# A change to a kernel

A Trainium2 kernel in Tile. Each change is traced through the code before it is run; then its result is given, and at the end why.

## The inputs

From the reference program:

~~~python
D_MODEL = 1024
BATCH = 1
SEQ = 512
DEPTH = 2
N_MIXERS = 3
N_SSD_LAYERS = (DEPTH + 2) // N_MIXERS
N_S5_LAYERS = (DEPTH + 1) // N_MIXERS
N_DSA_LAYERS = DEPTH // N_MIXERS
NORM_EPS = 1e-6
FFN_DIM = 2816
SSD_INNER = 2 * D_MODEL
SSD_HEAD_DIM = 64
SSD_HEADS = SSD_INNER // SSD_HEAD_DIM
SSD_GROUPS = 8
SSD_HEADS_PER_GROUP = SSD_HEADS // SSD_GROUPS
SSD_STATE = 128
SSD_CONV = 4
SSD_CONV_DIM = SSD_INNER + 2 * SSD_GROUPS * SSD_STATE
SSD_PROJ = SSD_INNER + SSD_CONV_DIM + SSD_HEADS
SCAN_CHUNK_MAX = 256
S5_GROUP_WIDTH = 16
S5_GROUPS = D_MODEL // S5_GROUP_WIDTH
S5_STATE = 64
ATTN_HEADS = 16
ATTN_HEAD_DIM = D_MODEL // ATTN_HEADS
IDX_HEADS = 8
IDX_DIM = 64
TOPK_MAX = 256
QUERY_BLOCK = 128
ROPE_THETA = 10000.0
DSA_Q = ATTN_HEADS * ATTN_HEAD_DIM
DSA_PROJ = DSA_SPLITS[-1] + IDX_HEADS
kernel_name = "hybrid_ssd_s5_dsa_macaron"
~~~

The reference program's inputs, by name, type and shape:

~~~text
x: float32 [1, 512, 1024]
ffn1_norm: float32 [2, 1024]
ffn1_w_in: float32 [2, 1024, 5632]
ffn1_w_out: float32 [2, 2816, 1024]
mix_norm: float32 [2, 1024]
ffn2_norm: float32 [2, 1024]
ffn2_w_in: float32 [2, 1024, 5632]
ffn2_w_out: float32 [2, 2816, 1024]
ssd_in_proj: float32 [1, 1024, 6176]
ssd_conv_w: float32 [1, 4, 4096]
ssd_conv_b: float32 [1, 4096]
ssd_dt_bias: float32 [1, 32]
ssd_a_log: float32 [1, 32]
ssd_d: float32 [1, 32]
ssd_gate_norm: float32 [1, 2048]
ssd_out_proj: float32 [1, 2048, 1024]
s5_b_re: float32 [1, 64, 64, 16]
s5_b_im: float32 [1, 64, 64, 16]
s5_c_re: float32 [1, 64, 16, 64]
s5_c_im: float32 [1, 64, 16, 64]
s5_lam_re: float32 [1, 64, 64]
s5_lam_im: float32 [1, 64, 64]
s5_log_step: float32 [1, 64]
s5_d: float32 [1, 1024]
s5_glu_w: float32 [1, 1024, 2048]
s5_glu_b: float32 [1, 2048]
dsa_in_proj: float32 [0, 1024, 1736]
dsa_out_proj: float32 [0, 1024, 1024]
final_norm: float32 [1024]
~~~

## The kernel

This version passes the check below. Parts that the changes do not touch are left out, as marked.

~~~python
import math
from contextlib import ExitStack
import concourse.bass as bass
import concourse.tile as tile
from concourse import mybir
from concourse.masks import make_identity
from concourse._compat import with_exitstack
F32 = mybir.dt.float32
F32R = mybir.dt.float32r
I32 = mybir.dt.int32
AF = mybir.ActivationFunctionType
OP = mybir.AluOpType
AX = mybir.AxisListType
T = 512
D = 1024
KD = 8
FF = 2816
FT = 22
FH = 11
NG = 8
EPS = 1e-6
MAGIC = 12582912.0
MAN = {mybir.EngineType.PE}
STAGES = ["f1_0", "ssd", "f2_0", "f1_1", "s5", "f2_1"]
@with_exitstack
def trunk_kernel(ctx, tc, x, ffn1_norm, ffn1_w_in, ffn1_w_out, mix_norm, ffn2_norm, ffn2_w_in, ffn2_w_out,
# ... lines 27 to 30 left out
    V, S, G, PE = nc.vector, nc.scalar, nc.gpsimd, nc.tensor
    const = ctx.enter_context(tc.tile_pool(name="const", bufs=1))
    wpool = ctx.enter_context(tc.tile_pool(name="wpool", bufs=3))
    hpool = ctx.enter_context(tc.tile_pool(name="hpool", bufs=8))
    work = ctx.enter_context(tc.tile_pool(name="work", bufs=2))
    psum = ctx.enter_context(tc.tile_pool(name="psum", bufs=4, space=bass.MemoryType.PSUM))
    dram = ctx.enter_context(tc.tile_pool(name="dram", bufs=1, space=bass.MemoryType.DRAM))
    def mm_ps():
        return psum.tile([128, 512], F32, tag="mm", name="mm", bufs=4)
    def aux_ps():
        return psum.tile([128, 512], F32, tag="aux", name="aux", bufs=4)
    def rows_ap(src, r0, n, w=128):
        return bass.AP(tensor=src.tensor, offset=src.offset + r0 * w, ap=[[w, n], [1, w]])
    ident = const.tile([128, 128], F32, name="ident")
    G.memset(ident, 0.0)
    make_identity(nc, ident)
    identr = const.tile([128, 128], F32R, name="identr")
    V.tensor_copy(identr, ident)
    ones = const.tile([128, 128], F32, name="ones")
    V.memset(ones, 1.0)
    kmask = const.tile([128, 16], F32, name="kmask")
    V.tensor_reduce(kmask, ident.rearrange("p (k q) -> p k q", q=8), axis=AX.X, op=OP.add)
    qres = const.tile([128, 8], F32, name="qres")
    V.tensor_reduce(qres, ident.rearrange("p (k q) -> p q k", q=8), axis=AX.X, op=OP.add)
    qsel = const.tile([128, 128], F32, name="qsel")
    V.tensor_copy(qsel.rearrange("p (c q) -> p c q", q=8), qres[:, None, :].to_broadcast([128, 16, 8]))
    perm = const.tile([128, 128], F32, name="perm")
    V.tensor_copy(perm.rearrange("p (c q) -> p c q", q=8), ident.rearrange("p (q c) -> p c q", q=8))
    xT = [const.tile([128, T], F32, name=f"xT{d}") for d in range(KD)]
    xin_es = ExitStack()
    xin = xin_es.enter_context(tc.tile_pool(name="xin", bufs=1))
    xt4 = xin.tile([128, 4, D], F32, name="xt4")
# ... lines 63 to 65 left out
    vrow = [xin.tile([n, 128], F32, name=f"vrow{i}") for i, n in enumerate((104, 128, 18, 16))]
    cols = [const.tile([128, v.shape[0]], F32, name=f"cols{i}") for i, v in enumerate(vrow)]
    C = {"f1": (3, 0), "cw": (1, 0), "sd": (2, 0), "dtb": (2, 16), "al": (2, 17)}
    def cols_of(i):
        n = vrow[i].shape[0]
        p = aux_ps()
        PE.transpose(p[:, :n], vrow[i], ident[0:n, 0:n])
        V.tensor_copy(cols[i], p[:, :n])
# ... lines 74 to 82 left out
    sdr = xin.tile([16, 2], F32, name="sdr")
# ... lines 84 to 88 left out
    def col(nm, j=0, n=1):
        i, r0 = C[nm]
        return cols[i][:, r0 + j:r0 + j + n]
    def newton_rsqrt(ps4, n, scale):
        v = work.tile([128, 16], F32, name="nw_v")[:, :n]
        hv = work.tile([128, 16], F32, name="nw_h")[:, :n]
        y = work.tile([128, 16], F32, name="nw_y")[:, :n]
        a = work.tile([128, 16], F32, name="nw_a")[:, :n]
        V.tensor_scalar(v, ps4, scale, EPS, op0=OP.mult, op1=OP.add)
        V.tensor_scalar(hv, v, -0.5, None, op0=OP.mult)
        V.tensor_scalar(a.bitcast(I32), v.bitcast(I32), 1, None, op0=OP.logical_shift_right)
        V.tensor_scalar(y.bitcast(I32), a.bitcast(I32), -1, 0x5f3759df, op0=OP.mult, op1=OP.add)
        for _ in range(3):
# ... lines 102 to 104 left out
        return y
    def compact_sum(accs, p=None, first=True, last=True):
        p = p or aux_ps()
        for i, acc in enumerate(accs):
            for c in range(4):
                for q in range(4):
                    PE.matmul(p[q * 32:(q + 1) * 32, c:c + 1], acc[:, c * 128 + q * 32:c * 128 + q * 32 + 32],
                              ones[:, 0:1], start=first and i == 0 and c == 0, stop=last and i == len(accs) - 1,
                              skip_group_check=True)
        return p
    def bcast_rows(y4):
        p = aux_ps()
        for c in range(4):
            PE.transpose(p[:, c * 128:(c + 1) * 128], y4[:, c:c + 1].to_broadcast([128, 128]), ident)
        return p
    class Prep:
        def __init__(self, kind, gain, sink=None):
            self.kind, self.gain, self.sink = kind, gain, sink
            self.H, self.L = [None] * KD, [None] * KD
            self.acc = None
        def square(self, d):
            sq = work.tile([128, T], F32, name="sq")
            S.activation(sq, xT[d], AF.Square)
            if d == 0:
                self.acc = work.tile([128, T], F32, name="acc", bufs=1)
                V.tensor_copy(self.acc, sq)
            elif d < KD - 1:
                V.tensor_tensor(self.acc, self.acc, sq, op=OP.add)
            else:
                self.ps = compact_sum([self.acc, sq])
        def take(self, d):
            g = col(self.gain[0], self.gain[1] + d)
            if self.kind == "hilo":
                h = hpool.tile([128, T], F32R, name="hH")
                S.activation(h, xT[d], AF.Copy, scale=g)
                lo = hpool.tile([128, T], F32R, name="hL")
                V.scalar_tensor_tensor(lo, xT[d], g, h.bitcast(F32), op0=OP.mult, op1=OP.subtract)
                self.H[d], self.L[d] = h, lo
                self.square(d)
            else:
                self.square(d)
                self.sink(d, g)
        def finish(self):
            self.y4 = newton_rsqrt(self.ps[:, 0:4], 4, 1.0 / D)
            if self.kind == "hilo":
                self.rbc = work.tile([128, T], F32, name="rbc")
                S.copy(self.rbc, bcast_rows(self.y4))
    def load_w(src, kt, eng=None):
        st = wpool.tile([128, KD, 128], F32, name="wst", bufs=4)[:, :kt]
        (eng or nc.sync).dma_start(st, src.rearrange("(k p) c -> p k c", p=128))
        return split_w(st, kt)
    def split_w(st, kt):
        hi = wpool.tile([128, KD, 128], F32R, name="whi", bufs=3)[:, :kt]
        S.copy(hi, st)
        lo = wpool.tile([128, KD, 128], F32R, name="wlo", bufs=3)[:, :kt]
        V.tensor_tensor(lo, st, hi.bitcast(F32), op=OP.subtract)
        return hi, lo
    def proj(ps, w, H, L, first=True, last=True):
        hi, lo = w
        n = len(H)
        for k in range(n):
            PE.matmul(ps, hi[:, k], H[k], start=first and k == 0, stop=False)
            PE.matmul(ps, hi[:, k], L[k], start=False, stop=False)
            PE.matmul(ps, lo[:, k], H[k], start=False, stop=last and k == n - 1)
    def ffn(pr, w_in, w_out, nxt, fill=()):
        fill = list(fill)
        def pop():
            if fill:
                fill.pop(0)()
        with tc.tile_pool(name="ffn", bufs=2) as fp:
            for half in range(2):
                AH, AL = [], []
                for f in range(half * FH, half * FH + FH):
                    pg, pu = mm_ps(), mm_ps()
                    wg = load_w(w_in[:, f * 128:(f + 1) * 128], KD)
                    proj(pg, wg, pr.H, pr.L)
                    wu = load_w(w_in[:, FF + f * 128:FF + (f + 1) * 128], KD)
                    proj(pu, wu, pr.H, pr.L)
                    gt = fp.tile([128, T], F32, name="gt")
                    V.tensor_tensor(gt, pg, pr.rbc, op=OP.mult)
                    sg = fp.tile([128, T], F32, name="sg")
                    S.activation(sg, gt, AF.Silu)
                    up = fp.tile([128, T], F32, name="up")
                    V.tensor_tensor(up, pu, pr.rbc, op=OP.mult)
                    V.tensor_tensor(up, up, sg, op=OP.mult)
                    ah = fp.tile([128, T], F32R, name="ah", bufs=FH)
                    S.copy(ah, up)
                    al = fp.tile([128, T], F32R, name="al", bufs=FH)
                    V.tensor_tensor(al, up, ah.bitcast(F32), op=OP.subtract)
                    AH.append(ah)
                    AL.append(al)
                    pop()
                f0 = half * FH * 128
                for d in range(KD):
                    po = mm_ps()
                    for a, b in ((0, 6), (6, FH)):
                        w = load_w(w_out[f0 + a * 128:f0 + b * 128, d * 128:(d + 1) * 128], b - a)
                        proj(po, w, AH[a:b], AL[a:b], first=a == 0, last=b == FH)
                    V.scalar_tensor_tensor(xT[d], po, 0.5, xT[d], op0=OP.mult, op1=OP.add)
                    if half == 1:
                        nxt.take(d)
                    pop()
            while fill:
                fill.pop(0)()
        nxt.finish()
    def ssd(pr, nxt):
        w_in, w_out = ssd_in_proj[0], ssd_out_proj[0]
        with ExitStack() as es:
            sc = es.enter_context(tc.tile_pool(name="ssdc", bufs=1))
            sp = es.enter_context(tc.tile_pool(name="ssd", bufs=2))
            wd = wpool.tile([128, KD, 128], F32, name="wst", bufs=4)
# ... lines 216 to 220 left out
            v = sp.tile([128, T], F32, name="y")
            V.tensor_tensor(v, pd, pr.rbc, op=OP.mult)
            V.tensor_scalar(v, v, col("dtb"), None, op0=OP.add)
            ax = sp.tile([128, T], F32, name="m")
            V.scalar_tensor_tensor(ax, v, -1.0, v, op0=OP.mult, op1=OP.max)
            ex = sp.tile([128, T], F32, name="m")
            S.activation(ex, ax, AF.Exp, scale=-1.0)
            w1 = sp.tile([128, T], F32, name="cv")
            V.tensor_scalar(w1, ex, 1.0, None, op0=OP.add)
            ln = sp.tile([128, T], F32, name="y")
            S.activation(ln, w1, AF.Ln)
            rw = sp.tile([128, T], F32, name="m")
# ... lines 233 to 235 left out
            dt = sp.tile([128, T], F32, name="m")
            V.scalar_tensor_tensor(dt, v, 0.0, ln, op0=OP.max, op1=OP.add)
            V.tensor_tensor(dt, dt, w1, op=OP.subtract)
            acol = sc.tile([128, 1], F32, name="acol")
            S.activation(acol, col("al"), AF.Exp)
            V.tensor_scalar(acol, acol, -1.0, None, op0=OP.mult)
            dA = sp.tile([128, T], F32, name="y")
            V.tensor_scalar(dA, dt, acol, None, op0=OP.mult)
            rst = sp.tile([128, 4, 128], F32, tag="cb", name="rst", bufs=1)
            V.memset(rst, 1.0)
            V.memset(rst[:, :, 0:1], 0.0)
            cs = sp.tile([128, T], F32, name="y")
            V.tensor_tensor_scan(cs, rst.rearrange("p a b -> p (a b)"), dA, 0.0, op0=OP.mult, op1=OP.add)
            cse = sc.tile([128, 4], F32, name="cse")
            V.tensor_copy(cse, cs[:, 127::128])
            ew = sp.tile([128, T], F32, name="cv")
# ... lines 252 to 254 left out
            dce = sc.tile([128, 4], F32, name="dce")
            S.activation(dce, cse, AF.Exp)
            pack = sp.tile([128, T], F32, name="m")
# ... lines 258 to 260 left out
            tok = sc.tile([128, 4, 128], F32, name="tok")
            cshl = sc.tile([128, T], F32R, name="cshl")
            S.copy(cshl, cs)
            V.tensor_tensor(cshl[32:64], cs[32:64], cshl[32:64].bitcast(F32), op=OP.subtract)
            sel = sc.tile([128, 32], F32R, name="sel")
# ... lines 266 to 268 left out
            mneg = sc.tile([128, 128], F32R, name="mneg")
            mf = sp.tile([128, 128], F32, name="mf", bufs=1)
# ... lines 271 to 274 left out
            dd = sp.tile([32, 4, 32], F32, name="dd", bufs=1)
            V.tensor_tensor(dd, ident[0:32, None, 0:32].to_broadcast([32, 4, 32]),
                            dce[0:32, :, None].to_broadcast([32, 4, 32]), op=OP.mult)
            decS = sc.tile([128, 4, 32], F32, name="decS")
            def dt_tok():
                ptk = aux_ps()
                for c in range(4):
                    PE.transpose(ptk[:, c * 128:(c + 1) * 128], pack[:, c * 128:(c + 1) * 128], ident)
                V.tensor_copy(tok.rearrange("p a b -> p (a b)"), ptk)
                pds = aux_ps()
                PE.matmul(pds[:, :128], ones[0:32], dd.rearrange("p a b -> p (a b)"), start=True, stop=True)
                V.tensor_copy(decS.rearrange("p a b -> p (a b)"), pds[:, :128])
            def conv(ct):
# ... lines 288 to 290 left out
                raw = sp.tile([128, T + 4], F32, name="raw")
                G.memset(raw[:, 0:4], 0.0)
                V.tensor_tensor(raw[:, 4:], p, pr.rbc, op=OP.mult)
                cv = sp.tile([128, T], F32, name="cv")
# ... lines 295 to 299 left out
            def silu(cv, ct, nm):
                o = sp.tile([128, T], F32, name=nm)
                S.activation(o, cv, AF.Silu, bias=col("cb", ct))
                return o
            YH, YL = [None] * 16, [None] * 16
            pend = []
            def pop():
                if pend:
                    pend.pop(0)()
            def out_rows(a, b, last=False):
                for d in range(KD):
                    po = mm_ps()
                    proj(po, load_w(w_out[a * 128:b * 128, d * 128:(d + 1) * 128], b - a), YH[a:b], YL[a:b])
                    V.tensor_tensor(xT[d], po, xT[d], op=OP.add)
                    if last:
                        nxt.take(d)
                    pop()
            def gate(ct, nm):
                p = mm_ps()
                proj(p, load_w(w_in[:, ct * 128:(ct + 1) * 128], KD), pr.H, pr.L)
                z = sp.tile([128, T], F32, name="cv")
                V.tensor_tensor(z, p, pr.rbc, op=OP.mult)
                sz = sp.tile([128, T], F32, name=nm)
                S.activation(sz, z, AF.Silu)
                return sz
            def scan(g, BT, CT, XS, SZ):
                st = {}
                def head():
# ... lines 328 to 331 left out
                    st["cb"] = sp.tile([128, T], F32, name="cb", bufs=1)
                    S.copy(st["cb"], pcb)
                    dtx = sp.tile([128, 4, 256], F32, name="dtx", bufs=1)
                    wx = sp.tile([128, 3, 256], F32, name="wx", bufs=1)
# ... lines 336 to 351 left out
                    btok = sp.tile([128, 384], F32, name="btok", bufs=1)
                    S.copy(btok, pbt[:, :384])
                    st["dtx"], st["wx"], st["bt"] = dtx, wx, btok
                def states():
                    SS = [None] * 4
# ... lines 357 to 360 left out
                    for c in range(3):
                        sn = sp.tile([128, 256], F32, name=f"st{c + 1}", bufs=1)
# ... lines 363 to 372 left out
                def decay(e):
                    M = []
                    for hh in range(2):
# ... lines 376 to 379 left out
                        m = sp.tile([128, T], F32, name="m")
# ... lines 381 to 386 left out
                def outp(e):
                    M = st["M", e]
                    selp = sp.tile([128, 2, 64], F32R, name="selp")
# ... lines 390 to 393 left out
                    ecs = sp.tile([128, T], F32, name="ecs")
# ... lines 395 to 407 left out
                    y = sp.tile([128, T], F32, name="y")
# ... lines 409 to 411 left out
                    sq = work.tile([128, T], F32, name="sq")
                    S.activation(sq, y, AF.Square)
                    st["y", e], st["sq", e] = y, sq
                def norm():
                    st["r"] = newton_rsqrt(compact_sum([st["sq", 0], st["sq", 1]])[:, 0:4], 4, 1.0 / 256)
                def final():
                    pb = bcast_rows(st["r"])
                    for e in range(2):
                        yn = st["y", e]
                        V.scalar_tensor_tensor(yn, yn, col("gn", 2 * g + e), pb, op0=OP.mult, op1=OP.mult)
                        yh = sp.tile([128, T], F32R, name="yh", bufs=8)
                        S.copy(yh, yn)
                        yl = sp.tile([128, T], F32R, name="yl", bufs=8)
                        V.tensor_tensor(yl, yn, yh.bitcast(F32), op=OP.subtract)
                        YH[2 * g + e], YL[2 * g + e] = yh, yl
                def both(*fs):
                    return lambda: [f() for f in fs]
# ... lines 429 to 432 left out
            for g in range(NG):
                BT = silu(conv(16 + g), 16 + g, "BT")
                pop()
                CT = silu(conv(24 + g), 24 + g, "CT")
                pop()
                XS, SZ = [], []
# ... lines 439 to 461 left out
    s5 = {}
    def s5_setup(pp, part):
        if part == 0:
            s5["H"] = dram.tile([128, 64, 128], F32, name="d_H")
            s5["P"] = dram.tile([128, 64, 256], F32, name="d_P")
            s5["t"] = [dram.tile([128, 2, 8, 64], F32, name=f"d_t{i}") for i in range(8)]
        d_H, d_P, d_t = s5["H"], s5["P"], s5["t"]
        st = {}
        def sm(nm, n=64):
            return pp.tile([128, n], F32, name="p_" + nm, bufs=1)
        def tt(o, a, b, op):
            V.tensor_tensor(o, a, b, op=op)
# ... lines 474 to 490 left out
        def load():
            st["step"] = sm("step")
            G.dma_start(st["step"], bass.AP(tensor=s5_log_step.tensor, offset=s5_log_step.offset, ap=[[0, 128], [1, 64]]))
            lrow = pp.tile([64, 2, 2, 64], F32, name="p_lrow", bufs=1)
# ... lines 495 to 503 left out
            sg = pp.tile([128, 2], F32, name="p_sg", bufs=1)
# ... lines 505 to 508 left out
        def load_bc(i):
            gs = slice(i * 8, i * 8 + 8)
            for nm, top, bot in (("B1", s5_b_re, s5_b_im), ("B2", s5_b_im, s5_b_re)):
                st[nm, i] = pp.tile([128, 8, 16], F32, name="p_" + nm, bufs=2)
# ... lines 513 to 515 left out
            crow = pp.tile([128, 3, 64], F32, name="p_crow", bufs=2)
# ... lines 517 to 521 left out
            st["C", i] = pp.tile([128, 2, 8, 16], F32, name="p_C", bufs=2)
            S.copy(st["C", i].rearrange("p a g c -> p (a g c)"), p[:, 0:256])
        def load_d():
            drow = pp.tile([64, 16], F32, name="p_drow", bufs=1)
# ... lines 526 to 528 left out
            dT = pp.tile([16, 64], F32, name="p_dT", bufs=1)
            V.tensor_copy(dT, p[0:16, 0:64])
            st["dT"] = dT
            zz = pp.tile([16, 112], F32, name="p_zz", bufs=1)
# ... lines 533 to 536 left out
        def lam():
# ... lines 538 to 565 left out
            PR = pp.tile([128, 9, 64], F32, name="p_PR", bufs=1)
            PI = pp.tile([128, 9, 64], F32, name="p_PI", bufs=1)
# ... lines 568 to 571 left out
            tA = pp.tile([128, 8, 64], F32, name="p_tA", bufs=1)
            def cmul(oR, oI, aR, aI, bR, bI, t_):
                tt(oR, aR, bR, OP.mult)
                tt(t_, aI, bI, OP.mult)
                tt(oR, oR, t_, OP.subtract)
                tt(oI, aR, bI, OP.mult)
                tt(t_, aI, bR, OP.mult)
                tt(oI, oI, t_, OP.add)
# ... lines 580 to 601 left out
            ER = pp.tile([128, 8, 64], F32, tag="p_w", name="p_ER", bufs=5)
            EI = pp.tile([128, 8, 64], F32, tag="p_w", name="p_EI", bufs=5)
            cmul(ER, EI, PR[:, 0:8], PI[:, 0:8], c0r[:, None, :].to_broadcast([128, 8, 64]),
                 c0i[:, None, :].to_broadcast([128, 8, 64]), tA)
            for nm, e in (("ER", ER), ("EI", EI)):
                st[nm] = pp.tile([128, 64, 8], F32, name="p_r" + nm, bufs=1)
# ... lines 608 to 612 left out
            s5["rho"] = const.tile([128, 64], F32, name="rho")
            V.tensor_copy(s5["rho"], ea)
            V.tensor_scalar(s, s, st["sg"][:, 0:1], None, op0=OP.mult)
            def usq(cc, ss):
                tt(t, cc, ss, OP.mult)
                tt(cc, cc, cc, OP.mult)
                tt(d1, ss, ss, OP.mult)
                tt(den, cc, d1, OP.add)
                tt(cc, cc, d1, OP.subtract)
                V.tensor_scalar(den, den, -1.0, 2.0, op0=OP.mult, op1=OP.add)
                tt(cc, cc, den, OP.mult)
                V.scalar_tensor_tensor(ss, t, 2.0, den, op0=OP.mult, op1=OP.mult)
            for _ in range(3):
                usq(c, s)
            UC = pp.tile([128, 6, 64], F32, name="p_UC", bufs=1)
            US = pp.tile([128, 2, 6, 64], F32, name="p_US", bufs=1)
# ... lines 629 to 635 left out
            V.tensor_scalar(PR.rearrange("p a b -> p (a b)"), PR.rearrange("p a b -> p (a b)"), st["sg"][:, 0:1], None, op0=OP.mult)
# ... lines 637 to 639 left out
        def tables(i):
            gs = slice(i * 8, i * 8 + 8)
            cs = pp.tile([128, 2, 8, 64], F32, name="p_cs", bufs=2)
            tb = pp.tile([128, 2, 8, 32], F32, name="p_tb", bufs=1)
# ... lines 644 to 657 left out
        def ops(i):
            gs = slice(i * 4, i * 4 + 4)
            Ht = pp.tile([128, 4, 16, 8], F32, tag="p_w", name="p_Ht", bufs=5)
            t2 = pp.tile([128, 4, 9, 16], F32, tag="p_w", name="p_t2", bufs=5)
            def bm(a, m):
                return a[:, :, gs].rearrange("p m g -> p g m")[:, :, :, None].to_broadcast([128, 4, m, 16])
            def bc(a, m):
                return a[:, :, None, :].to_broadcast([128, 4, m, 16])
            def be(a):
                return a[:, gs][:, :, None, :].to_broadcast([128, 4, 16, 8])
            def bb(a):
                return a[:, :, :, None].to_broadcast([128, 4, 16, 8])
# ... lines 670 to 678 left out
            G9 = pp.tile([128, 4, 9, 16], F32, tag="p_w", name="p_G9", bufs=5)
# ... lines 680 to 683 left out
        def ops_pe(i):
# ... lines 685 to 691 left out
            hs = pp.tile([128, 4, 128], F32, tag="p_w", name="p_hs", bufs=5)
# ... lines 693 to 698 left out
            if i % 2 == 0:
                st["ks"] = pp.tile([16, 8, 128], F32, name="p_ks", bufs=1)
# ... lines 701 to 711 left out
        def save():
            for nm in keep:
                s5[nm] = dram.tile(list(st[nm].shape), F32, name="d_" + nm)
                G.dma_start(s5[nm], st[nm])
        def restore():
            for nm, n in zip(keep, (576, 576, 512, 512)):
                t_ = pp.tile([128, n], F32, name="p_" + nm, bufs=1)
                v = s5[nm]
                st[nm] = t_.rearrange("p (a b) -> p a b", a=v.shape[1])
                nc.sync.dma_start(st[nm], v)
            load_d()
# ... lines 723 to 729 left out
    def s5_sink(d, g):
        hp = s5["up"].tile([128, 8, 64], F32, name="s5u")
        S.activation(hp.rearrange("p q k -> p k q"), xT[d].rearrange("p (k q) -> p k q", q=8), AF.Copy, scale=g)
        if "u" not in s5:
            s5["u"] = [dram.tile([128, 8, 64], F32, name=f"d_u{i}") for i in range(KD)]
            s5["y"] = [dram.tile([128, 8, 64], F32, name=f"d_y{i}") for i in range(KD)]
        nc.scalar.dma_start(s5["u"][d], hp)
    fl = lambda a: a.rearrange("p g k -> p (g k)")
    gs8 = lambda i: slice(i * 8, i * 8 + 8)
    s5_ops = {}
    def ops_for(i):
        if i not in s5_ops:
            sp = s5["op"]
            tb = sp.tile([128, 2, 8, 64], F32, name="tb", bufs=2)
            nc.sync.dma_start(tb, s5["t"][i])
            H = sp.tile([128, 8, 128], F32, name="opH", bufs=3)
            nc.sync.dma_start(H, s5["H"][:, gs8(i)])
            P_ = sp.tile([128, 8, 256], F32, name="opP", bufs=2)
            nc.sync.dma_start(P_, s5["P"][:, gs8(i)])
            s5_ops[i] = tb, H, P_
        return s5_ops[i]
    def s5_stage(pr, nxt):
        with ExitStack() as es:
            sp = es.enter_context(tc.tile_pool(name="s5", bufs=2))
            rm = sp.tile([128, 4, 16], F32, name="rm", bufs=1)
            V.tensor_tensor(rm, kmask[:, None, :].to_broadcast([128, 4, 16]),
                            pr.y4[:, :, None].to_broadcast([128, 4, 16]), op=OP.mult)
            p = aux_ps()
            PE.matmul(p[:, 0:64], qsel, rm.rearrange("p a b -> p (a b)"), start=True, stop=True)
            rL = sp.tile([128, 64], F32, name="rL", bufs=1)
            V.tensor_copy(rL, p[:, 0:64])
            NR = 2
            res = {}
            def glu_cols(j):
                c0 = (j % 2) * D + (j // 2) * 128
                return s5_glu_w[0, :, c0:c0 + 128]
            def res_w(j):
                st = wpool.tile([128, KD, 128], F32, name="wst", bufs=4)
                G.dma_start(st, glu_cols(j).rearrange("(k p) c -> p k c", p=128))
                hi = [hpool.tile([128, 4, 128], F32R, tag="hH", name="hH") for _ in range(2)]
                lo = [hpool.tile([128, 4, 128], F32R, tag="hL", name="hL") for _ in range(2)]
                for i in range(2):
                    S.copy(hi[i], st[:, 4 * i:4 * i + 4])
                    V.tensor_tensor(lo[i], st[:, 4 * i:4 * i + 4], hi[i].bitcast(F32), op=OP.subtract)
                res[j] = (mm_ps(), hi, lo)
            GH, GL = [], []
            def scan_in(i):
                U = sp.tile([128, 8, 64], F32, name="U", bufs=3)
                nc.sync.dma_start(U, s5["u"][i].rearrange("(g c) q k -> (c q) g k", c=16))
                V.tensor_tensor(U, U, rL[:, None, :].to_broadcast([128, 8, 64]), op=OP.mult)
                tb, W, P_ = ops_for(i)
                rh = sp.tile([128, 8, 64], F32, name="rh")
                G.memset(rh[:, :, 0:1], 0.0)
                G.tensor_copy(rh[:, :, 1:], s5["rho"][:, gs8(i)][:, :, None].to_broadcast([128, 8, 63]))
                pb = aux_ps()
                for g in range(8):
                    s = slice(g * 64, g * 64 + 64)
                    for hf in range(2):
                        m = slice(hf * 64, hf * 64 + 64)
                        PE.matmul(pb[m, s], W[:, g, m], U[:, g], start=True, stop=True)
                z1 = sp.tile([128, T], F32, name="z1")
                z2 = sp.tile([128, T], F32, name="z2")
                S.copy(z2[0:64], pb[64:128])
                S.copy(z2[64:128], pb[0:64])
                V.tensor_tensor(z1, pb, fl(tb[:, 0]), op=OP.mult)
                V.tensor_tensor(z2, z2, fl(tb[:, 1]), op=OP.mult)
                V.tensor_tensor(z1, z1, z2, op=OP.add)
                z = sp.tile([128, 8, 64], F32, name="z", bufs=1)
                V.tensor_tensor_scan(fl(z), fl(rh), z1, 0.0, op0=OP.mult, op1=OP.add)
                return U, tb, P_, z
            def scan_out(i, U, tb, P_, z):
                v1 = sp.tile([128, 8, 64], F32, name="v1")
                v2 = sp.tile([128, 8, 64], F32, name="v2", bufs=1)
                G.memset(v1[:, :, 0:1], 0.0)
                S.copy(v2[0:64, :, 1:64], z[64:128, :, 0:63])
                S.copy(v2[64:128, :, 1:64], z[0:64, :, 0:63])
                V.tensor_tensor(v1[:, :, 1:64], z[:, :, 0:63], tb[:, 0, :, 0:63], op=OP.mult)
                V.tensor_tensor(v2[:, :, 1:64], v2[:, :, 1:64], tb[:, 1, :, 0:63], op=OP.mult)
                V.tensor_tensor(v1[:, :, 1:64], v1[:, :, 1:64], v2[:, :, 1:64], op=OP.subtract)
                py = aux_ps()
                for g in range(8):
                    for hf in range(2):
                        o = py[hf * 64:(hf + 1) * 64, g * 64:g * 64 + 64]
                        PE.matmul(o, P_[:, g, 128 + hf * 64:192 + hf * 64], U[:, g], start=True, stop=False)
                        PE.matmul(o, P_[:, g, hf * 64:64 + hf * 64], v1[:, g], start=False, stop=True)
                gy = sp.tile([128, 8, 64], F32, tag="gy", name="gy", bufs=3)
                S.activation(fl(gy), py, AF.Gelu_apprx_tanh)
                pp = aux_ps()
                PE.matmul(pp, perm, fl(gy), start=True, stop=True)
                gq = sp.tile([128, 8, 64], F32, tag="gy", name="gq", bufs=3)
                S.copy(fl(gq), pp)
                nc.sync.dma_start(s5["y"][i].rearrange("(g c) q k -> (c q) g k", c=16), gq)
                gn = sp.tile([128, T], F32, tag="gy", name="gn", bufs=3)
                nc.sync.dma_start(gn, fl(s5["y"][i]))
                gh = sp.tile([128, T], F32R, name="gh", bufs=8)
                S.copy(gh, gn)
                gl = sp.tile([128, T], F32R, name="gl", bufs=8)
                V.tensor_tensor(gl, gn, gh.bitcast(F32), op=OP.subtract)
                GH.append(gh)
                GL.append(gl)
            def glu_k(i):
                for j in range(2 * NR):
                    ps, hi, lo = res[j]
                    proj(ps, (hi[i // 4][:, i % 4:i % 4 + 1], lo[i // 4][:, i % 4:i % 4 + 1]), GH[i:i + 1], GL[i:i + 1],
                         first=i == 0, last=i == KD - 1)
            def glu_out(d, pv, pg):
                sg = sp.tile([128, T], F32, tag="z1", name="sg")
                S.activation(sg, pg, AF.Sigmoid, bias=col("gb", 8 + d))
                V.scalar_tensor_tensor(sg, pv, col("gb", d), sg, op0=OP.add, op1=OP.mult)
                xv = xT[d].rearrange("p (k q) -> p q k", q=8)
                V.tensor_tensor(xv, xv, sg.rearrange("p (q k) -> p q k", q=8), op=OP.add)
                nxt.take(d)
            pend = None
            for j in range(2 * NR):
                res_w(j)
            for i in range(KD):
                a = scan_in(i)
                if pend:
                    scan_out(i - 1, *pend)
                if i >= 3:
                    glu_k(i - 3)
                pend = a
            scan_out(KD - 1, *pend)
            for i in range(KD - 3, KD):
                glu_k(i)
            for d in range(NR):
                glu_out(d, res[2 * d][0], res[2 * d + 1][0])
            for d in range(NR, KD):
                pp = []
                for j in (2 * d, 2 * d + 1):
                    pp.append(aux_ps() if d in (2, 3) else mm_ps())
# ... lines 861 to 864 left out
    def fin_sink(d, g):
        if "o" not in fin:
            fin["o"] = fin["p"].tile([128, 4, D], F32, name="fo", bufs=1)
        xg = fin["p"].tile([128, T], F32, name="xg")
        S.activation(xg, xT[d], AF.Copy, scale=g)
        p = aux_ps()
        for t in range(4):
            PE.transpose(p[:, t * 128:(t + 1) * 128], xg[:, t * 128:(t + 1) * 128], ident)
        V.tensor_copy(fin["o"][:, :, d * 128:(d + 1) * 128], p.rearrange("p (t c) -> p t c", t=4))
    def prep_for(st):
        if st is None:
            fin["p"] = ctx.enter_context(tc.tile_pool(name="fin", bufs=2))
            return Prep("final", ("fin", 0), fin_sink)
        if st == "ssd":
            return Prep("hilo", ("mix", 0))
        if st == "s5":
            s5["up"] = ctx.enter_context(tc.tile_pool(name="s5u", bufs=2))
            return Prep("s5", ("mix", 8), s5_sink)
        L = int(st[-1])
        return Prep("hilo", (st[:2], 8 * L))
# ... lines 885 to 900 left out
        before = [s for s in stages[:stages.index("s5")] if s[0] == "f"]
        s5_pre = before[-3:-1]
    op_es = ExitStack()
    for i, s in enumerate(stages[:-1]):
        pr, prep = prep, prep_for(stages[i + 1])
        nxt = prep
# ... lines 907 to 909 left out
        elif s == "s5":
            s5_stage(pr, nxt)
            op_es.close()
        else:
            L = int(s[-1])
            wi, wo = (ffn1_w_in, ffn1_w_out) if s[:2] == "f1" else (ffn2_w_in, ffn2_w_out)
            if s in s5_pre:
                with tc.tile_pool(name="pre", bufs=2) as pp:
                    ffn(pr, wi[L], wo[L], nxt, fill=s5_setup(pp, s5_pre.index(s)))
            elif stages[i + 1] == "s5":
                s5["op"] = op_es.enter_context(tc.tile_pool(name="s5op", bufs=2))
                ffn(pr, wi[L], wo[L], nxt, fill=[lambda: None] * 6 + [lambda: ops_for(0), lambda: ops_for(1)])
# ... lines 922 to 926 left out
_INS = ["x", "ffn1_norm", "ffn1_w_in", "ffn1_w_out", "mix_norm", "ffn2_norm", "ffn2_w_in", "ffn2_w_out",
# ... lines 928 to 930 left out
_OUTS = [((1, 512, 1024), "float32")]
def kernel(**inputs):
# ... lines 933 to 939 left out
    for name in _INS:
        a = _np.ascontiguousarray(inputs[name])
        arrays[f"in_{name}_dram"] = a
        args.append(nc.dram_tensor(f"in_{name}_dram", a.shape, _mybir.dt.from_np(a.dtype), kind="ExternalInput").ap())
    for i, (shape, dtype) in enumerate(_OUTS):
        dt = _mybir.dt.from_np(_np.dtype(dtype))
        args.append(nc.dram_tensor(f"out_{i}_dram", shape, dt, kind="ExternalOutput").ap())
# ... lines 947 to 951 left out
~~~

## The check

Each version is built for the chip and then run in the instruction-level simulator with its race detector on. The run must end, and the outputs must be finite and agree with the reference within bounds. A version can fail by a data race, a semaphore race, a deadlock, NaN or inf, wrong values, a read of memory that it has not written, or a refusal by the build. The simulator fills memory that was never written with NaN and refuses most reads of bytes that still belong to an earlier tile. Tile gives a tile its slot at its first write; tiles of one tag take their slots in the order in which the code first writes them, while other ready work may be reordered; a deadlock over slots is found when the kernel is built. The race detector takes semaphore waits and drains, with what follows from them, as order. Queue order serves between TensorE's matmuls and transposes, except in the row-tile case below; on another engine it does not order a compute instruction's write after an earlier compute instruction's read, whatever the distance. It also counts as data races, when nothing orders them, two engines on one PSUM bank and 32-partition quadrant, reads included; two matmuls from different row tiles of one tiling mode into one bank and quadrant; and two Pool instructions in which different Q7 cores both read or both write the same 16 partitions, the cores being counted from each operand's start partition. A wait on an engine's compute instruction covers its earlier compute instructions. Most reads of SBUF or PSUM bytes last written under another tensor's name are refused, padding included.

## Change 1, to the kernel above

~~~diff
--- before.py
+++ after.py
@@ -16,7 +16,7 @@
 KD = 8
 FF = 2816
 FT = 22
-FH = 11
+PARTS = ((0, 8), (8, 15), (15, 22))
 NG = 8
 EPS = 1e-6
 MAGIC = 12582912.0
@@ -54,8 +54,6 @@
     V.tensor_reduce(qres, ident.rearrange("p (k q) -> p q k", q=8), axis=AX.X, op=OP.add)
     qsel = const.tile([128, 128], F32, name="qsel")
     V.tensor_copy(qsel.rearrange("p (c q) -> p c q", q=8), qres[:, None, :].to_broadcast([128, 16, 8]))
-    perm = const.tile([128, 128], F32, name="perm")
-    V.tensor_copy(perm.rearrange("p (c q) -> p c q", q=8), ident.rearrange("p (q c) -> p c q", q=8))
     xT = [const.tile([128, T], F32, name=f"xT{d}") for d in range(KD)]
     xin_es = ExitStack()
     xin = xin_es.enter_context(tc.tile_pool(name="xin", bufs=1))
@@ -172,9 +170,9 @@
             if fill:
                 fill.pop(0)()
         with tc.tile_pool(name="ffn", bufs=2) as fp:
-            for half in range(2):
+            for a, b in PARTS:
                 AH, AL = [], []
-                for f in range(half * FH, half * FH + FH):
+                for f in range(a, b):
                     pg, pu = mm_ps(), mm_ps()
                     wg = load_w(w_in[:, f * 128:(f + 1) * 128], KD)
                     proj(pg, wg, pr.H, pr.L)
@@ -182,26 +180,22 @@
                     proj(pu, wu, pr.H, pr.L)
                     gt = fp.tile([128, T], F32, name="gt")
                     V.tensor_tensor(gt, pg, pr.rbc, op=OP.mult)
-                    sg = fp.tile([128, T], F32, name="sg")
-                    S.activation(sg, gt, AF.Silu)
+                    S.activation(gt, gt, AF.Silu)
                     up = fp.tile([128, T], F32, name="up")
                     V.tensor_tensor(up, pu, pr.rbc, op=OP.mult)
-                    V.tensor_tensor(up, up, sg, op=OP.mult)
-                    ah = fp.tile([128, T], F32R, name="ah", bufs=FH)
+                    V.tensor_tensor(up, up, gt, op=OP.mult)
+                    ah = fp.tile([128, T], F32R, name="ah", bufs=8)
                     S.copy(ah, up)
-                    al = fp.tile([128, T], F32R, name="al", bufs=FH)
+                    al = fp.tile([128, T], F32R, name="al", bufs=8)
                     V.tensor_tensor(al, up, ah.bitcast(F32), op=OP.subtract)
                     AH.append(ah)
                     AL.append(al)
                     pop()
-                f0 = half * FH * 128
                 for d in range(KD):
                     po = mm_ps()
-                    for a, b in ((0, 6), (6, FH)):
-                        w = load_w(w_out[f0 + a * 128:f0 + b * 128, d * 128:(d + 1) * 128], b - a)
-                        proj(po, w, AH[a:b], AL[a:b], first=a == 0, last=b == FH)
+                    proj(po, load_w(w_out[a * 128:b * 128, d * 128:(d + 1) * 128], b - a), AH, AL)
                     V.scalar_tensor_tensor(xT[d], po, 0.5, xT[d], op0=OP.mult, op1=OP.add)
-                    if half == 1:
+                    if b == FT:
                         nxt.take(d)
                     pop()
             while fill:
@@ -732,53 +726,56 @@
         S.activation(hp.rearrange("p q k -> p k q"), xT[d].rearrange("p (k q) -> p k q", q=8), AF.Copy, scale=g)
         if "u" not in s5:
             s5["u"] = [dram.tile([128, 8, 64], F32, name=f"d_u{i}") for i in range(KD)]
-            s5["y"] = [dram.tile([128, 8, 64], F32, name=f"d_y{i}") for i in range(KD)]
         nc.scalar.dma_start(s5["u"][d], hp)
     fl = lambda a: a.rearrange("p g k -> p (g k)")
     gs8 = lambda i: slice(i * 8, i * 8 + 8)
-    s5_ops = {}
-    def ops_for(i):
-        if i not in s5_ops:
+    s5_in, s5_out = {}, {}
+    def in_ops(i):
+        if i not in s5_in:
             sp = s5["op"]
-            tb = sp.tile([128, 2, 8, 64], F32, name="tb", bufs=2)
+            U = sp.tile([128, 8, 64], F32, name="U", bufs=2)
+            H = sp.tile([128, 8, 128], F32, name="opH", bufs=2)
+            nc.sync.dma_start(H, s5["H"][:, gs8(i)])
+            nc.sync.dma_start(U, s5["u"][i].rearrange("(g c) q k -> (c q) g k", c=16))
+            tb = sp.tile([128, 2, 8, 64], F32, name="tb", bufs=3)
             nc.sync.dma_start(tb, s5["t"][i])
-            H = sp.tile([128, 8, 128], F32, name="opH", bufs=3)
-            nc.sync.dma_start(H, s5["H"][:, gs8(i)])
-            P_ = sp.tile([128, 8, 256], F32, name="opP", bufs=2)
-            nc.sync.dma_start(P_, s5["P"][:, gs8(i)])
-            s5_ops[i] = tb, H, P_
-        return s5_ops[i]
+            s5_in[i] = U, H, tb
+        return s5_in[i]
+    def out_ops(i, h):
+        if (i, h) not in s5_out:
+            P_ = s5["op"].tile([128, 4, 256], F32, name="opP", bufs=5)
+            nc.sync.dma_start(P_, s5["P"][:, i * 8 + h * 4:i * 8 + h * 4 + 4])
+            s5_out[i, h] = P_
+        return s5_out[i, h]
+    NR = 2
+    res = {}
+    def glu_cols(j):
+        c0 = (j % 2) * D + (j // 2) * 128
+        return s5_glu_w[0, :, c0:c0 + 128]
+    def res_w(j):
+        st = wpool.tile([128, KD, 128], F32, name="wst", bufs=4)
+        nc.sync.dma_start(st, glu_cols(j).rearrange("(k p) c -> p k c", p=128))
+        hi = [hpool.tile([128, 4, 128], F32R, tag="hH", name="hH") for _ in range(2)]
+        lo = [hpool.tile([128, 4, 128], F32R, tag="hL", name="hL") for _ in range(2)]
+        for i in range(2):
+            S.copy(hi[i], st[:, 4 * i:4 * i + 4])
+            V.tensor_tensor(lo[i], st[:, 4 * i:4 * i + 4], hi[i].bitcast(F32), op=OP.subtract)
+        res[j] = (hi, lo)
     def s5_stage(pr, nxt):
         with ExitStack() as es:
             sp = es.enter_context(tc.tile_pool(name="s5", bufs=2))
-            rm = sp.tile([128, 4, 16], F32, name="rm", bufs=1)
+            rm = s5["op"].tile([128, 4, 16], F32, name="rm", bufs=1)
             V.tensor_tensor(rm, kmask[:, None, :].to_broadcast([128, 4, 16]),
                             pr.y4[:, :, None].to_broadcast([128, 4, 16]), op=OP.mult)
             p = aux_ps()
             PE.matmul(p[:, 0:64], qsel, rm.rearrange("p a b -> p (a b)"), start=True, stop=True)
-            rL = sp.tile([128, 64], F32, name="rL", bufs=1)
+            rL = s5["op"].tile([128, 64], F32, name="rL", bufs=1)
             V.tensor_copy(rL, p[:, 0:64])
-            NR = 2
-            res = {}
-            def glu_cols(j):
-                c0 = (j % 2) * D + (j // 2) * 128
-                return s5_glu_w[0, :, c0:c0 + 128]
-            def res_w(j):
-                st = wpool.tile([128, KD, 128], F32, name="wst", bufs=4)
-                G.dma_start(st, glu_cols(j).rearrange("(k p) c -> p k c", p=128))
-                hi = [hpool.tile([128, 4, 128], F32R, tag="hH", name="hH") for _ in range(2)]
-                lo = [hpool.tile([128, 4, 128], F32R, tag="hL", name="hL") for _ in range(2)]
-                for i in range(2):
-                    S.copy(hi[i], st[:, 4 * i:4 * i + 4])
-                    V.tensor_tensor(lo[i], st[:, 4 * i:4 * i + 4], hi[i].bitcast(F32), op=OP.subtract)
-                res[j] = (mm_ps(), hi, lo)
-            GH, GL = [], []
-            def scan_in(i):
-                U = sp.tile([128, 8, 64], F32, name="U", bufs=3)
-                nc.sync.dma_start(U, s5["u"][i].rearrange("(g c) q k -> (c q) g k", c=16))
+            GH, GL = [None] * KD, [None] * KD
+            def scan(i):
+                U, W, tb = in_ops(i)
                 V.tensor_tensor(U, U, rL[:, None, :].to_broadcast([128, 8, 64]), op=OP.mult)
-                tb, W, P_ = ops_for(i)
-                rh = sp.tile([128, 8, 64], F32, name="rh")
+                rh = sp.tile([128, 8, 64], F32, name="rh", bufs=1)
                 G.memset(rh[:, :, 0:1], 0.0)
                 G.tensor_copy(rh[:, :, 1:], s5["rho"][:, gs8(i)][:, :, None].to_broadcast([128, 8, 63]))
                 pb = aux_ps()
@@ -788,50 +785,53 @@
                         m = slice(hf * 64, hf * 64 + 64)
                         PE.matmul(pb[m, s], W[:, g, m], U[:, g], start=True, stop=True)
                 z1 = sp.tile([128, T], F32, name="z1")
-                z2 = sp.tile([128, T], F32, name="z2")
-                S.copy(z2[0:64], pb[64:128])
-                S.copy(z2[64:128], pb[0:64])
+                z2 = sp.tile([128, 8, 64], F32, name="z2")
+                S.copy(fl(z2)[0:64], pb[64:128])
+                S.copy(fl(z2)[64:128], pb[0:64])
                 V.tensor_tensor(z1, pb, fl(tb[:, 0]), op=OP.mult)
-                V.tensor_tensor(z2, z2, fl(tb[:, 1]), op=OP.mult)
-                V.tensor_tensor(z1, z1, z2, op=OP.add)
+                V.tensor_tensor(fl(z2), fl(z2), fl(tb[:, 1]), op=OP.mult)
+                V.tensor_tensor(z1, z1, fl(z2), op=OP.add)
                 z = sp.tile([128, 8, 64], F32, name="z", bufs=1)
                 V.tensor_tensor_scan(fl(z), fl(rh), z1, 0.0, op0=OP.mult, op1=OP.add)
-                return U, tb, P_, z
-            def scan_out(i, U, tb, P_, z):
                 v1 = sp.tile([128, 8, 64], F32, name="v1")
-                v2 = sp.tile([128, 8, 64], F32, name="v2", bufs=1)
+                v2 = sp.tile([128, 8, 64], F32, name="z2")
                 G.memset(v1[:, :, 0:1], 0.0)
                 S.copy(v2[0:64, :, 1:64], z[64:128, :, 0:63])
                 S.copy(v2[64:128, :, 1:64], z[0:64, :, 0:63])
                 V.tensor_tensor(v1[:, :, 1:64], z[:, :, 0:63], tb[:, 0, :, 0:63], op=OP.mult)
                 V.tensor_tensor(v2[:, :, 1:64], v2[:, :, 1:64], tb[:, 1, :, 0:63], op=OP.mult)
                 V.tensor_tensor(v1[:, :, 1:64], v1[:, :, 1:64], v2[:, :, 1:64], op=OP.subtract)
-                py = aux_ps()
-                for g in range(8):
-                    for hf in range(2):
-                        o = py[hf * 64:(hf + 1) * 64, g * 64:g * 64 + 64]
-                        PE.matmul(o, P_[:, g, 128 + hf * 64:192 + hf * 64], U[:, g], start=True, stop=False)
-                        PE.matmul(o, P_[:, g, hf * 64:64 + hf * 64], v1[:, g], start=False, stop=True)
-                gy = sp.tile([128, 8, 64], F32, tag="gy", name="gy", bufs=3)
-                S.activation(fl(gy), py, AF.Gelu_apprx_tanh)
-                pp = aux_ps()
-                PE.matmul(pp, perm, fl(gy), start=True, stop=True)
-                gq = sp.tile([128, 8, 64], F32, tag="gy", name="gq", bufs=3)
-                S.copy(fl(gq), pp)
-                nc.sync.dma_start(s5["y"][i].rearrange("(g c) q k -> (c q) g k", c=16), gq)
-                gn = sp.tile([128, T], F32, tag="gy", name="gn", bufs=3)
-                nc.sync.dma_start(gn, fl(s5["y"][i]))
-                gh = sp.tile([128, T], F32R, name="gh", bufs=8)
-                S.copy(gh, gn)
-                gl = sp.tile([128, T], F32R, name="gl", bufs=8)
-                V.tensor_tensor(gl, gn, gh.bitcast(F32), op=OP.subtract)
-                GH.append(gh)
-                GL.append(gl)
+                return U, v1
+            def mix(i, ins, gy):
+                for h in range(2):
+                    py = aux_ps()
+                    for w, first in ((128, True), (0, False)):
+                        for g in range(4):
+                            for e in range(2):
+                                PE.matmul(py[e * 64:e * 64 + 64, g * 128:g * 128 + 128], ins[e][0 if first else 1][:, h * 4 + g],
+                                          out_ops(i + e, h)[:, g, w:w + 128], start=first and g == 0,
+                                          stop=not first and g == 3, skip_group_check=True)
+                    S.activation(gy[:, :, h * 4:h * 4 + 4].rearrange("p q g c -> p g q c"),
+                                 py.rearrange("p (g q c) -> p g q c", g=4, q=8), AF.Gelu_apprx_tanh)
+            def channels(i, gy):
+                for e in range(2):
+                    GH[i + e] = sp.tile([128, T], F32R, name="gh", bufs=8)
+                    GL[i + e] = sp.tile([128, T], F32R, name="gl", bufs=8)
+                for h in range(2):
+                    pt = aux_ps()
+                    for q in range(4):
+                        PE.transpose(pt[:, q * 128:q * 128 + 128], gy[:, h * 4 + q].rearrange("p g c -> p (g c)"), ident)
+                    pv = pt.rearrange("p (q e k) -> p q e k", q=4, e=2)
+                    for e in range(2):
+                        gh, gl = [t_[i + e][:, h * 256:h * 256 + 256].rearrange("p (q k) -> p q k", q=4) for t_ in (GH, GL)]
+                        S.copy(gh, pv[:, :, e])
+                        V.tensor_tensor(gl, pv[:, :, e], gh.bitcast(F32), op=OP.subtract)
+            rps = [mm_ps() for _ in range(2 * NR)]
             def glu_k(i):
                 for j in range(2 * NR):
-                    ps, hi, lo = res[j]
-                    proj(ps, (hi[i // 4][:, i % 4:i % 4 + 1], lo[i // 4][:, i % 4:i % 4 + 1]), GH[i:i + 1], GL[i:i + 1],
-                         first=i == 0, last=i == KD - 1)
+                    hi, lo = res[j]
+                    proj(rps[j], (hi[i // 4][:, i % 4:i % 4 + 1], lo[i // 4][:, i % 4:i % 4 + 1]), GH[i:i + 1],
+                         GL[i:i + 1], first=i == 0, last=i == KD - 1)
             def glu_out(d, pv, pg):
                 sg = sp.tile([128, T], F32, tag="z1", name="sg")
                 S.activation(sg, pg, AF.Sigmoid, bias=col("gb", 8 + d))
@@ -839,24 +839,32 @@
                 xv = xT[d].rearrange("p (k q) -> p q k", q=8)
                 V.tensor_tensor(xv, xv, sg.rearrange("p (q k) -> p q k", q=8), op=OP.add)
                 nxt.take(d)
-            pend = None
-            for j in range(2 * NR):
-                res_w(j)
-            for i in range(KD):
-                a = scan_in(i)
-                if pend:
-                    scan_out(i - 1, *pend)
-                if i >= 3:
+            ins = {}
+            for i in range(0, KD + 2, 2):
+                if i < KD:
+                    ins[i] = scan(i), scan(i + 1)
+                if i:
+                    gy = sp.tile([128, 8, 8, 16], F32, name="gy", bufs=1)
+                    mix(i - 2, ins[i - 2], gy)
+                if i >= 4:
+                    glu_k(i - 4)
                     glu_k(i - 3)
-                pend = a
-            scan_out(KD - 1, *pend)
-            for i in range(KD - 3, KD):
+                if i:
+                    channels(i - 2, gy)
+            p0, w0 = aux_ps(), load_w(glu_cols(2 * NR), KD, eng=G)
+            n0 = KD - 2
+            proj(p0, [w_[:, :n0] for w_ in w0], GH[:n0], GL[:n0], last=False)
+            for i in (KD - 2, KD - 1):
                 glu_k(i)
+            proj(p0, [w_[:, n0:] for w_ in w0], GH[n0:], GL[n0:], first=False)
             for d in range(NR):
-                glu_out(d, res[2 * d][0], res[2 * d + 1][0])
+                glu_out(d, rps[2 * d], rps[2 * d + 1])
             for d in range(NR, KD):
                 pp = []
                 for j in (2 * d, 2 * d + 1):
+                    if j == 2 * NR:
+                        pp.append(p0)
+                        continue
                     pp.append(aux_ps() if d in (2, 3) else mm_ps())
                     proj(pp[-1], load_w(glu_cols(j), KD, eng=G), GH, GL)
                 glu_out(d, *pp)
@@ -871,6 +879,7 @@
         for t in range(4):
             PE.transpose(p[:, t * 128:(t + 1) * 128], xg[:, t * 128:(t + 1) * 128], ident)
         V.tensor_copy(fin["o"][:, :, d * 128:(d + 1) * 128], p.rearrange("p (t c) -> p t c", t=4))
+    op_es, up_es = ExitStack(), ExitStack()
     def prep_for(st):
         if st is None:
             fin["p"] = ctx.enter_context(tc.tile_pool(name="fin", bufs=2))
@@ -878,7 +887,8 @@
         if st == "ssd":
             return Prep("hilo", ("mix", 0))
         if st == "s5":
-            s5["up"] = ctx.enter_context(tc.tile_pool(name="s5u", bufs=2))
+            s5["op"] = op_es.enter_context(tc.tile_pool(name="s5op", bufs=2))
+            s5["up"] = up_es.enter_context(tc.tile_pool(name="s5u", bufs=2))
             return Prep("s5", ("mix", 8), s5_sink)
         L = int(st[-1])
         return Prep("hilo", (st[:2], 8 * L))
@@ -900,7 +910,6 @@
     if "s5" in stages:
         before = [s for s in stages[:stages.index("s5")] if s[0] == "f"]
         s5_pre = before[-3:-1]
-    op_es = ExitStack()
     for i, s in enumerate(stages[:-1]):
         pr, prep = prep, prep_for(stages[i + 1])
         nxt = prep
@@ -908,7 +917,8 @@
             with tc.manual_schedule(engines=MAN):
                 ssd(pr, nxt)
         elif s == "s5":
-            s5_stage(pr, nxt)
+            with tc.manual_schedule(engines=MAN):
+                s5_stage(pr, nxt)
             op_es.close()
         else:
             L = int(s[-1])
@@ -917,8 +927,17 @@
                 with tc.tile_pool(name="pre", bufs=2) as pp:
                     ffn(pr, wi[L], wo[L], nxt, fill=s5_setup(pp, s5_pre.index(s)))
             elif stages[i + 1] == "s5":
-                s5["op"] = op_es.enter_context(tc.tile_pool(name="s5op", bufs=2))
-                ffn(pr, wi[L], wo[L], nxt, fill=[lambda: None] * 6 + [lambda: ops_for(0), lambda: ops_for(1)])
+                fill = [lambda: None] * 46
+                for j in range(2):
+                    for h in range(2):
+                        fill[24 + 4 * h + 2 * j] = lambda j=j, h=h: out_ops(j, h)
+                for j in range(2):
+                    fill[40 + 2 * j] = lambda j=j: in_ops(j)
+                fill[44] = lambda: out_ops(2, 0)
+                for j in range(2 * NR):
+                    fill[39 + 2 * j] = lambda j=j: res_w(j)
+                ffn(pr, wi[L], wo[L], nxt, fill=fill)
+                up_es.close()
             else:
                 ffn(pr, wi[L], wo[L], nxt)
     for t in range(4):
~~~

### Trace

1. The diff, in order.
 - `PARTS` replaces `FH`: FFN tiles of 8, 7 and 7.
 - `perm` is removed.
 - `ffn`: `sg` folds into `gt`; `ah`/`al` get bufs=8; there is one `w_out` load per `d`.
 - `d_y` is removed. `in_ops` has tags `U` (2), `opH` (2), `tb` (3); `out_ops` has `opP` (5, half size).
 - `res_w` moves out of the stage and no longer takes a PSUM tile; its DMA moves to sync.
 - `rm` and `rL` move to pool `s5op`.
 - `scan` merges the recurrence and the `v1` work; `v2` shares tag `z2`; `rh` goes to bufs=1.
 - `mix` and `channels` replace the `perm` matmul and the DRAM round trip. `rps` takes four `mm` banks.
 - The stage loop goes in pairs, with `p0` in `aux`.
 - Pools `s5op` and `s5u` open in `prep_for("s5")`; `up_es` closes after the FFN.
 - `s5_stage` runs under `tc.manual_schedule(engines=MAN)`, with MAN = PE.
 - The fill list becomes 46 entries.

2. `PARTS` loop. Part 1 is f=0..7, `a=0,b=8`: eight `ah` tiles in eight slots. Its `w_out` rows are 0..1023, so kt=8 fits `wst`. Part 2 is f=8..14, rows 1024..1919, kt=7. Part 3 is f=15..21, kt=7, and `b == FT` holds there only. Does `proj` start and stop correctly? `n = len(H)` is 8 or 7, and the defaults give first at k=0 and last at n-1. Part 2's first `ah` waits for the last part 1 `proj`, which is earlier in the code. The variable `b` is not reassigned inside. `S.activation(gt, gt, AF.Silu)` is elementwise in place. This hunk closes.

3. Pops. Part 1 gives 16 (0..15), part 2 gives 15 (16..30), part 3 gives 15: f takes 31..37 and d takes 38..45. Are `hH` slots free at `res_w`? `res_w` runs at 39, 41, 43 and 45, after the last read of `pr.H` at f=21. Four calls times two tiles make 8 `hH` and 8 `hL`, equal to the bufs of `hpool`. The "s5" Prep takes no `hH`. Is `u[0]` written before `in_ops(0)` at pop 40? `nxt.take(0)` comes just before pop 38, and `u[1]` before pop 39; the DMA to `s5["u"][d]` is traced and Tile orders the read. The even indices 40, 42, 44 and the odd 39..45 do not collide.

4. Is `s5["P"]` complete at pop 24 of `f1_1`? `before` is `f1_0, f2_0, f1_1`, so `s5_pre` is the first two and setup ends in `f2_0`. The writers lie partly in left-out lines of `ops_pe`. Tile tracks the DRAM tile.

5. Pool nesting. `s5op` opens, then `s5u`, then the inner `ffn` pool opens and closes, then `up_es.close()` comes, then `s5` opens and closes, then `op_es.close()`. `prep_for("f2_1")` opens nothing and `fin` opens later. The order is last-in first-out. Space: `s5op` holds U 4, opH 8, tb 12, opP 20 KiB plus 512 B, about 44.5 KiB. The FFN pool falls from 56 to 40 KiB. Before, 36+4+56 = 96; now 44.5+4+40 = 88.5. In the stage, 52+44.5 is below the earlier 104.5. No growth.

6. `opP` slots. Fills give (0,0), (1,0), (0,1), (1,1), (2,0): five. `mix(2)` asks for (3,0), the sixth, which needs (0,0). Its last reader is in `mix(0)`, h=0, earlier on TensorE. (2,1) and (3,1) take the slots of (1,0) and (0,1), also finished by then. `mix(4)` takes (1,1) for (4,0) and (2,0) for (5,0); both are behind. This chain moves.

7. The stage loop by hand, for `U` with bufs=2.
 - i=0: `ins[0] = scan(0), scan(1)`. U0 and U1 came from the fills and hold both slots. `if i:` is false, so no `mix` runs.
 - i=2: `ins[2] = scan(2), scan(3)` comes first. `scan(2)` calls `in_ops(2)`, whose first write of U2 is `nc.sync.dma_start(U, s5["u"][i]...)`. It needs the slot of U0.
 
 Who reads U0 last? `scan` ends with `return U, v1`, and `mix(0)` uses `ins[e][0 if first else 1][:, h * 4 + g]` as the stationary operand, so U0 is read by `mix(i - 2, ins[i - 2], gy)`, written after `scan(2)` and `scan(3)`. The release of U0 thus depends on matmuls of `mix(0)`.

8. Can `mix(0)` go ahead of `scan(2)`? The matmuls of `scan(2)` are `PE.matmul(pb[m, s], W[:, g, m], U[:, g], ...)` and read U2. The change wraps the stage in `with tc.manual_schedule(engines=MAN)`, and MAN holds TensorE, so its instructions keep the written order: `scan(2)`, `scan(3)`, then `mix(0)`. The cycle is: `mix(0)` on TensorE waits behind the `scan(2)` matmuls; these wait for the scaled U2; U2's DMA waits for the U0 slot; U0 waits for `mix(0)`. Earlier `U` had bufs=3 with a lag of one, and TensorE could be reordered. Four are alive here. Nothing printed breaks the cycle.

9. Does `v1` (bufs=2) form a second cycle? v1 of `scan(2)` waits for `mix(0)`. The `scan(3)` matmuls need only U3, `opH` and `pb`, not `z` or `v1`. `opH` 2 and 3 reuse slots released by scans 0 and 1. So `v1` by itself lets TensorE reach `mix(0)`; only `U` closes the loop.

10. `mix` values. The removed `perm` took row q*16+c to column c*8+q, so P's output columns are (q c), as `"p (g q c) -> p g q c"` reads them. `start` at g=0, per `e`, clears a bank over partitions 0-63 or 64-127. The PSUM page of the Trainium skill says matmuls without the flag then overwrite clear columns and add onto set ones: w=128 with g=1..3 overwrites, w=0 adds. K is 128, so there are no row tiles. Values hold.

11. `channels`. The input `gy[:, h*4+q]` is 128 by (g c), with rows e*64+k. Its transpose gives channel by (e k), matching `"p (q e k)"`. h=0 fills columns 0..255 of `gh`, h=1 fills 256..511. ACT and DVE both read `pt`; Tile orders same-bank pairs. `rps` takes 4 `mm` banks, `p0` one `aux`; d=2 skips j=4 and takes one more.

12. Weighing. The FFN, the fills, the pool order and the layouts hold. The `U` cycle is met on every schedule, since TensorE order is fixed and the third `U` cannot get a slot, so it comes before any run. The forecast is a deadlock over slots found at the build, on the DMA of U2 in `in_ops(2)`.

Verdict before the run: it deadlocks (chance of passing: 5 in 100).

### Result

The version deadlocked.

~~~text
DeadlockException: Deadlock detected!
Tile opP_13327 (needed by I-13328, InstDMACopy from kernel.py::747) is waiting for a slot of tag 'opP' (without tag= or offset=, a tile's tag is its name) of pool 's5op' (bufs=5); all of that tag's slots are held by opP_11918, opP_11978, opP_12038, opP_12098, opP_12900.
Tile U_13089 (needed by I-13092, InstDMACopy from kernel.py::739) is waiting for a slot of tag 'U' (without tag= or offset=, a tile's tag is its name) of pool 's5op' (bufs=2); all of that tag's slots are held by U_12728, U_12814.
Tile whi_13837 (needed by I-13838, InstTensorCopy from kernel.py::156) is waiting for a slot of tag 'whi' (without tag= or offset=, a tile's tag is its name) of pool 'wpool' (bufs=3); all of that tag's slots are held by whi_13686, whi_13764, whi_13806.
Tile wst_13981 (needed by I-13982, InstDMACopy from kernel.py::152) is waiting for a slot of tag 'wst' (without tag= or offset=, a tile's tag is its name) of pool 'wpool' (bufs=4); all of that tag's slots are held by wst_13835, wst_13877, wst_13908, wst_13950.
Tile v1_13125 (needed by I-13127, InstMemset from kernel.py::798) is waiting for a slot of tag 'v1' (without tag= or offset=, a tile's tag is its name) of pool 's5' (bufs=2); all of that tag's slots are held by v1_13043, v1_13081.
Tile opH_13237 (needed by I-13238, InstDMACopy from kernel.py::738) is waiting for a slot of tag 'opH' (without tag= or offset=, a tile's tag is its name) of pool 's5op' (bufs=2); all of that tag's slots are held by opH_13090, opH_13134.
Tile rh_13140 (needed by I-13141, InstMemset from kernel.py::779) is waiting for a slot of tag 'rh' (without tag= or offset=, a tile's tag is its name) of pool 's5' (bufs=1); all of that tag's slots are held by rh_13096.
Tile tb_13284 (needed by I-13285, InstDMACopy from kernel.py::741) is waiting for a slot of tag 'tb' (without tag= or offset=, a tile's tag is its name) of pool 's5op' (bufs=3); all of that tag's slots are held by tb_13093, tb_13137, tb_13240.
[cut]
~~~

## Trying a fix

Step 7, with step 8's fixed TensorE order, found it: `U_13089` is U2, at `kernel.py::739`, while U0 and U1 (`U_12728`, `U_12814`) await `mix(0)`. U3 would block next, so four slots are needed. The printed list is cut; step 9 clears `v1_13125`.

~~~diff
--- before.py
+++ after.py
@@ -734,5 +734,5 @@
         if i not in s5_in:
             sp = s5["op"]
-            U = sp.tile([128, 8, 64], F32, name="U", bufs=2)
+            U = sp.tile([128, 8, 64], F32, name="U", bufs=4)
             H = sp.tile([128, 8, 128], F32, name="opH", bufs=2)
             nc.sync.dma_start(H, s5["H"][:, gs8(i)])
~~~

U0 to U3 fit, so TensorE passes the matmuls of `scan(2)` and `scan(3)` and reaches `mix(0)`, which frees the slots for U4 and U5; later pairs repeat this. The third `v1` waits only for `mix(0)`, and `z`, `rh` and `tb` lead back to nothing TensorE needs first. The pool gains 4 KiB: about 92.5 against 96 KiB in the FFN, 100.5 against 104.5 in the stage. A race or wrong value hidden by the build failure remains the main risk. Chance of passing: 85 in 100.

The patched version passed the check.

The run confirms that four slots are enough: with `bufs=4` the build orders every instruction and the check passes; the patched version was not run on a chip. The patch cures the fault and adds no order. It gives up 4 KiB of `s5op` per partition and no part of the change. That three slots would still block rests on the code, since no run tried it.

## Why change 1 failed

Two rules decide the case: Tile gives a slot only after the last use of the tile that held it, and an engine named in `MAN` keeps its written order. The kernel before the change was protected by the count: with a lag of one, two `U` tiles were alive against three slots, and TensorE was free to be reordered.

On a chip. The build stops while the instructions are being ordered, so no program exists and nothing reaches a chip.

The trace in hindsight. The forecast of the trace was right, and for the real cause. Steps 7 and 8 decided it, and they hold.

Step 9 is borne out by the patched version: it leaves `v1` at two slots, so that tag's wait was not a cycle by itself. Step 6 likewise: `opP` stays at five slots, and its wait dissolves once `mix(0)` can issue. The pass also bears out the values in steps 10 and 11.

Step 4 rested on left-out lines of the setup; the column order in step 10 was inferred from the removed `perm` lines.

To carry over. When a software-pipelined loop is put under a fixed TensorE order, count for each tag the tiles first written before the last use of the oldest one. If that use is a matmul, or waits for one, and a matmul queued ahead of that one needs a tile beyond `bufs` while all of that tag's slots are held by tiles whose last uses likewise come behind it on TensorE, the slots deadlock.
